# A change to a kernel

A Trainium2 kernel in raw Bass for eight cores. Each change is traced through the code before it is run; then its result is given, and at the end why.

## The inputs

From the reference program:

~~~python
D_MODEL = 2048
BATCH = 4
SEQ = 2048
DEPTH = 1
DEC_BATCH = 8
DEC_SEQ = 1
PAST_LEN = 16384
PAGE_SIZE = 128
ATT_WIDTH = D_MODEL // 2
CONV_WIDTH = D_MODEL - ATT_WIDTH
HEAD_DIM = 64
QK_DIM = 2 * HEAD_DIM
V_DIM = 2 * HEAD_DIM
N_HEADS = ATT_WIDTH // V_DIM
ROT_DIM = HEAD_DIM // 4
ROPE_THETA = 500000.0
CONV_KERNEL = 31
PLE_DIM = 256
Q_BLOCK = 128
EPS = 1e-6
D_IN = 4 * ATT_WIDTH + 3 * CONV_WIDTH
IN_SPLITS = (ATT_WIDTH, 2 * ATT_WIDTH, 3 * ATT_WIDTH, 4 * ATT_WIDTH, 4 * ATT_WIDTH + 2 * CONV_WIDTH)
NEG_INF = -1e30
def setup_inputs(seed: int = 0) -> dict:
    key = jax.random.key(seed)
    ks = jax.random.split(key, 32)
    n_pages = PAST_LEN // PAGE_SIZE
    n_used = DEC_BATCH * n_pages
    n_pool = n_used + n_used // 4
    f32 = jnp.float32
    nrm = lambda k, shp, sc: jax.random.normal(k, shp, f32) * sc
    perm = jax.random.permutation(ks[0], n_pool)[:n_used]
    return {
        "x_prompt": nrm(ks[1], (BATCH, SEQ, D_MODEL), 1.0),
        "x_sample": nrm(ks[2], (DEC_BATCH, DEC_SEQ, D_MODEL), 1.0),
        "p_prompt": nrm(ks[3], (DEPTH, BATCH, SEQ, PLE_DIM), 1.0),
        "p_sample": nrm(ks[4], (DEPTH, DEC_BATCH, DEC_SEQ, PLE_DIM), 1.0),
        "cache_k": nrm(ks[5], (DEPTH, n_pool, PAGE_SIZE, N_HEADS, QK_DIM), 1.0),
        "cache_v": nrm(ks[6], (DEPTH, n_pool, PAGE_SIZE, N_HEADS, V_DIM), 1.0),
        "state_conv": nrm(ks[7], (DEPTH, DEC_BATCH, CONV_KERNEL - 1, CONV_WIDTH), 1.0),
        "page_table": perm.reshape(DEC_BATCH, n_pages).astype(jnp.int32),
        "w_in": nrm(ks[8], (DEPTH, D_MODEL, D_IN), D_MODEL ** -0.5),
        "g_norm": 1.0 + nrm(ks[9], (DEPTH, D_MODEL), 0.02),
        "lam_q1": nrm(ks[10], (DEPTH, HEAD_DIM), 0.1),
        "lam_k1": nrm(ks[11], (DEPTH, HEAD_DIM), 0.1),
        "lam_q2": nrm(ks[12], (DEPTH, HEAD_DIM), 0.1),
        "lam_k2": nrm(ks[13], (DEPTH, HEAD_DIM), 0.1),
        "g_subln": 1.0 + nrm(ks[14], (DEPTH, V_DIM), 0.02),
        "w_dw": nrm(ks[15], (DEPTH, CONV_KERNEL, CONV_WIDTH), CONV_KERNEL ** -0.5),
        "b_dw": nrm(ks[16], (DEPTH, CONV_WIDTH), 0.02),
        "g_cln": 1.0 + nrm(ks[17], (DEPTH, CONV_WIDTH), 0.02),
        "b_cln": nrm(ks[18], (DEPTH, CONV_WIDTH), 0.02),
        "w_pw": nrm(ks[19], (DEPTH, CONV_WIDTH, CONV_WIDTH), CONV_WIDTH ** -0.5),
        "w_out": nrm(ks[20], (DEPTH, ATT_WIDTH + CONV_WIDTH, D_MODEL), (ATT_WIDTH + CONV_WIDTH) ** -0.5),
        "g_ple": 1.0 + nrm(ks[21], (DEPTH, D_MODEL), 0.02),
        "w_pg": nrm(ks[22], (DEPTH, D_MODEL, D_MODEL), D_MODEL ** -0.5),
        "w_ple": nrm(ks[23], (DEPTH, PLE_DIM, D_MODEL), PLE_DIM ** -0.5),
        "g_final": 1.0 + nrm(ks[24], (D_MODEL,), 0.02),
    }
~~~

## The kernel

This version passes the check below. Parts that the changes do not touch are left out, as marked.

~~~python
import math
import numpy as np
import concourse.bass as bass
import concourse.mybir as mybir
from concourse.bass_utils import run_bass_kernel_spmd
F32 = mybir.dt.float32
BF16 = mybir.dt.bfloat16
I32 = mybir.dt.int32
ALU = mybir.AluOpType
AF = mybir.ActivationFunctionType
AX = mybir.AxisListType
D = 2048
S = 1024
OWN = 1145
# ... lines 15 to 21 left out
CON, U, C, W, X, G, Q = 0, 10752, 47392, 80160, 112992, 162144, 195168
SBUF_END = 212832
NORM = ((0, 382), (382, 382), (764, 381), (0, 342), (342, 342), (684, 340))
TOK_Q = ((0, 382), (382, 382), (764, 261))
TOK_C = ((0, 342), (342, 342), (684, 340))
TOK_G = ((0, 512), (512, 512), (1024, 121))
TOK = ((0, 342), (342, 342), (684, 341))
class Sig:
# ... lines 30 to 35 left out
    def mark(self, *key):
        self.value += self.step
        self.counted[key] = self.value
        return self.sem, self.step
    def also(self, *key):
        self.counted[key] = self.value
    def at(self, *key):
        return (self.sem, 1) if self.table is None else (self.sem, self.table[key])
# ... lines 44 to 46 left out
def attention_pieces():
    rows, pieces = [], []
    for r in range(128):
# ... lines 50 to 52 left out
        mine = []
# ... lines 54 to 58 left out
def emit(table):
    nc = bass.Bass("TRN2", target_bir_lowering=False)
    sigs = {}
    def sig(name, step=1):
        sigs[name] = Sig(nc, name, table, step)
        return sigs[name]
    def din(name, shape, dtype=F32):
        return nc.dram_tensor(name, list(shape), dtype, kind="ExternalInput").ap()
    def dout(name, shape, dtype=F32):
        return nc.dram_tensor(name, list(shape), dtype, kind="ExternalOutput").ap()
# ... lines 69 to 77 left out
    cache_v2 = din("cache_v2", [1280 * 64, 2048])
# ... lines 79 to 108 left out
    def at(name, off, shape, dtype=F32):
        return nc.alloc_sbuf_tensor_at(name, list(shape), dtype, offset=SBUF0 + off)
# ... lines 111 to 124 left out
    wdw = con("wdw", [128, 8, 31])
    vecs = con("vecs", [128, 3, 8])
# ... lines 127 to 132 left out
    idx = con("idx", [128, 64], I32)
# ... lines 134 to 137 left out
    mx = con("mx", [128, 16])
# ... lines 139 to 147 left out
    pS = at("pS", fill[0] - 4160, [128, 130 * 16], BF16)
    odn = at("odn", fill[0] - 4160, [48, 512])
    uT = at("uT", U, [128, 16, OWN], BF16)
# ... lines 151 to 171 left out
    vst2 = [at(f"vst2{i}", W + 16384 + 1024 * i, [128, 256]) for i in range(4)]
# ... lines 173 to 176 left out
    osb = [at(f"osb{i}", C + 16384 + 2080 * i, [128, 2, 2, 129]) for i in range(2)]
    onb = at("onb", C + 20544, [128, 2, 128], BF16)
    gat = [at(f"gat{i}", C + 21056 + 512 * i, [128, 2, 128], BF16) for i in range(2)]
    sgb = [at(f"sgb{i}", C + 22080 + 2048 * i, [128, 512]) for i in range(2)]
    acc = at("acc", C + 26176, [128, S])
# ... lines 182 to 192 stand in the diff
    mu = at("mu", LN0, [128, 1026])
    var = at("var", LN0 + 4128, [128, 1026])
    cen = [at(f"cen{i}", LN0 + 8256 + 4128 * i, [128, 1026]) for i in range(2)]
    sqb = [at(f"sqb{i}", LN0 + 16512 + 2080 * i, [128, NTOK], BF16) for i in range(2)]
    gcT = at("gcT", U, [128, 8, NTOK], BF16)
    WF = (U + 16416, U + 24608, C, C + 8192, C + 16384, C + 24576, W + 24576, W + 32768)
    wf = [at(f"wf{i}", WF[i], [128, 16, 256], BF16) for i in range(8)]
    wple = at("wple", W + 16384, [128, 2, 2048], BF16)
    pTb = at("pTb", W, [128, 2, NTOK], BF16)
    fsq = [at(f"fsq{i}", W + 4128 + 2752 * i, [128, 4, 342], BF16) for i in range(2)]
    frs = [at(f"frs{i}", W + 9632 + 1376 * i, [128, 342]) for i in range(2)]
    fsg = [at(f"fsg{i}", W + 12384 + 1376 * i if i < 2 else U + 34848, [128, 342]) for i in range(3)]
    ps = nc.alloc_psum_tensor("ps", [128, 8, 512], F32)
    mm = sig("matmuls_done")
    ac = sig("act_done")
    vd = sig("dve_done")
    po = sig("pool_done")
    const_in = sig("const_in", 16)
    x_in = [[sig(f"x_in{i}{p}", 16) for p in range(4)] for i in range(2)]
    slab_in = [sig(f"slab_in{i}", 16) for i in range(3)]
    rows_in = sig("rows_in", 16)
    hist_in = sig("hist_in", 16)
    turn_in = [sig(f"turn_in{i}", 16) for i in range(2)]
    head_out = [sig(f"head_out{i}", 16) for i in range(2)]
    rot_rows = sig("rot_rows", 16)
    rot_in = sig("rot_in", 16)
    ks_out = sig("ks_out", 16)
    rot_out = sig("rot_out", 16)
    g_in = sig("g_in", 16)
    v_out = [sig(f"v_out{i}", 16) for i in range(4)]
    ga_out = [sig(f"ga_out{i}", 16) for i in range(6)]
# ... lines 224 to 230 stand in the diff
    e2_in = sig("e2_in", 16)
    def act_step(key, out, in_, func, **kw):
        act.activation(out=out, in_=in_, func=func, **kw).then_inc(*ac.mark(*key))
    Q_ORDER = [(h, k) for k in range(3) for h in range(2)] + [(h, k) for h in range(2, 8) for k in range(3)]
    GQ = {hk: g for g, hk in enumerate(Q_ORDER)}
    GK, GGA, GV = 24, 72, 120
    def slot(n):
        return n % 3 if n < 20 else n % 2
# ... lines 239 to 242 left out
    def sp_b():
# ... lines 244 to 267 left out
        for oc in range(16):
            for k, (t0, N) in enumerate(TOK):
                j = 3 * oc + k
                sp.wait_ge(*ac.at("ev", GGA + j))
                sp.dma_start(out=scr_gates[oc, :, t0:t0 + N], in_=gst[j % 6][:, 0:N]).then_inc(*ga_out[j % 6].mark(j))
# ... lines 273 to 307 left out
    def sp_x(i):
        t0, N = NORM[i]
        if i >= 2:
            sp.wait_ge(*vd.at("norm", i - 2))
        for p in range(4):
            sp.dma_start(out=xb[i % 2][:, 4 * p:4 * p + 4, 0:N], in_=x_norm[i][:, 4 * p:4 * p + 4, :]).then_inc(
# ... lines 314 to 335 left out
        for half in range(2):
# ... lines 337 to 341 left out
    def sp_rot(J):
        batch = J // 4 if J < 8 else 2 + (J - 8) // 8
        r0 = 64 * (batch % 2)
        sp.wait_ge(*po.at("ra", batch))
        sp.wait_ge(*po.at("rb", batch))
# ... lines 347 to 350 left out
        for half in range(2):
# ... lines 352 to 358 left out
        for half in range(2):
# ... lines 360 to 364 left out
    def pool_slab(n):
        if n >= 3:
            pool.wait_ge(*mm.at("slab", n - 2 if n >= 22 else 18 if n == 20 else 19 if n == 21 else n - 3))
        src = w_in_sl[n] if n < 28 else w_pw_sl[n - 28]
        pool.dma_start(out=wb[slot(n)][:], in_=src).then_inc(*slab_in[slot(n)].mark(n))
    def pool_keys(j0, j1):
        for j in range(j0, j1):
# ... lines 372 to 375 left out
            pool.indirect_dma_start(out=kc[j % 2][:], out_offset=None, in_=cache_k2[:, :],
                                    in_offset=bass.IndirectOffsetOnAxis(ap=idx[:, j:j + 1], axis=0)).then_inc(*k_in[j % 2].mark(j))
    def pool_rot(batch):
# ... lines 379 to 381 left out
        last = (2, 3) if batch == 0 else (6, 7) if batch == 1 else (14, 15) if batch == 2 else (22, 23)
# ... lines 383 to 388 left out
        pool.tensor_tensor(out=t, in0=a, in1=s, op=ALU.mult).then_inc(*po.mark("as", batch))
        pool.tensor_tensor(out=w, in0=b, in1=s, op=ALU.mult).then_inc(*po.mark("bs", batch))
        pool.wait_ge(*po.at("as", batch))
        pool.tensor_tensor(out=a, in0=a, in1=c, op=ALU.mult).then_inc(*po.mark("ac", batch))
        pool.wait_ge(*po.at("bs", batch))
        pool.tensor_tensor(out=b, in0=b, in1=c, op=ALU.mult).then_inc(*po.mark("bc", batch))
# ... lines 395 to 428 left out
    def group(g, rows, n, lhs, rhs, kc_):
        if g >= 6:
            pe.wait_ge(*ac.at("ev", g - 6))
        for c in range(kc_):
            ins = pe.matmul(ps[0:rows, bank(g), 0:n], lhs(c), rhs(c), start=(c == 0), stop=(c == kc_ - 1))
        ins.then_inc(*mm.mark("g", g))
    def w_tile(n, j):
        return lambda c: wb[slot(n)][:, c * 256 + j * 128:c * 256 + (j + 1) * 128]
    def x_cols(t, t0, n):
        return lambda c: t[:, c, t0:t0 + n]
    def pe_sums(i):
        for p in range(4):
# ... lines 441 to 443 left out
            for c in range(4):
                ins = pe.matmul(ps[:, 6 + i % 2, 0:NORM[i][1]], onesb[:], sq[p % 2][:, c, 0:NORM[i][1]], start=(p == 0 and c == 0),
# ... lines 446 to 476 left out
        for oc in range(16):
# ... lines 478 to 506 left out
        t0, n = TOK_Q[k]
# ... lines 508 to 529 left out
    def act_rot(batch):
        n = 64 if batch < 2 else 128
        for half in range(2):
            act.wait_ge(*po.at("rb" if half else "ra", batch))
            if half == 0:
                act.wait_ge(*po.at("rb", batch))
            act_step(("ro", batch, half), ro[half][0:n, 0:S], rr[batch][half][0:n, 0:S], AF.Copy, scale=0.125 if batch < 2 else 1.0)
    def act_ga(oc):
        for k, (t0, n) in enumerate(TOK):
# ... lines 539 to 593 left out
        for oc in range(16):
# ... lines 595 to 598 left out
    def dve_norm(i):
        t0, n = NORM[i]
# ... lines 601 to 604 left out
        for c in range(16):
            ins = dve.scalar_tensor_tensor(out=dst[:, c, t0:t0 + n], in0=xb[i % 2][:, c, 0:n], scalar=gn[:, c:c + 1],
                                           in1=rstd[i % 2][:, 0:n], op0=ALU.mult, op1=ALU.mult)
        ins.then_inc(*vd.mark("norm", i))
    def dve_consts():
        dve.wait_ge(*const_in.at("all"))
        for j in range(64):
            ins = dve.tensor_scalar(out=idx[:, j:j + 1], in0=ptT[:], scalar1=64.0, scalar2=float(j), op0=ALU.mult, op1=ALU.add)
        ins.then_inc(*vd.mark("idx"))
# ... lines 614 to 616 left out
        dve.tensor_reduce(out=lam[:, 0:2], in_=lamt[:], axis=AX.X, op=ALU.add).then_inc(*vd.mark("lam2"))
        dve.tensor_scalar(out=gsub[:], in0=gsub[:], scalar1=1.0 - LAM_INIT, scalar2=None, op0=ALU.mult).then_inc(*vd.mark("gsub"))
    def dve_lam():
# ... lines 620 to 622 left out
        dve.tensor_scalar(out=lam[:, 2:3], in0=lam[:, 2:3], scalar1=LAM_INIT, scalar2=None, op0=ALU.add).then_inc(*vd.mark("lam4"))
        dve.wait_ge(*vd.at("lam4"))
        dve.tensor_scalar(out=lam[:, 3:4], in0=lam[:, 2:3], scalar1=-1.0, scalar2=None, op0=ALU.mult).then_inc(*vd.mark("lam5"))
        dve.scalar_tensor_tensor(out=coef[:], in0=sel[:, 9:10], scalar=lam[0:48, 2:3], in1=sel[:, 8:9], op0=ALU.mult,
                                 op1=ALU.add).then_inc(*vd.mark("lam"))
    def dve_rot_row(key, row, r):
# ... lines 629 to 642 left out
        dve.tensor_tensor(out=x2, in0=x2, in1=t1, op=ALU.add).then_inc(*vd.mark("rot", key))
        dve.wait_ge(*vd.at("rot", key))
    def dve_keys():
        dve.wait_ge(*rows_in.at("qrep"))
        dve_rot_row("q", qrep[:, 0:1024], 128)
        dve.wait_ge(*po.at("sSelf"))
        for j in range(65):
# ... lines 650 to 659 left out
            dve.tensor_reduce(out=sS[0:r, 2 * j:2 * j + n, :], in_=kq.rearrange("p t (j d) -> p t j d", d=64), axis=AX.X,
                              op=ALU.add).then_inc(*vd.mark("dk", j))
        dve.wait_ge(*vd.at("dk", 64))
        dve.tensor_reduce(out=mx[:], in_=sS[:].rearrange("p t j -> p j t"), axis=AX.X, op=ALU.max).then_inc(*vd.mark("mx"))
# ... lines 664 to 678 left out
    pe_b()
    act_b()
    dve_b()
    ROWS, PIECES = attention_pieces()
    NP = len(PIECES)
# ... lines 684 to 690 stand in the diff
    KEYS = [0]
    for _, _, w in PIECES:
        KEYS.append(KEYS[-1] + w)
    def share(s):
# ... lines 695 to 734 stand in the diff
        if NUMBER[i] >= 2:
            before = BY_NUMBER[NUMBER[i] - 2]
            pe.wait_ge(*(ac if before[0] == "glu" and before[3] == 0 else vd).at(*before))
    def score_view(s, w):
# ... lines 739 to 741 left out
    def sp_att():
# ... lines 743 to 745 left out
        for b in range(32):
            qt, h = b // 4, 2 * (b % 4)
            if b >= 2:
                sp.wait_ge(*vd.at("turn", b - 2))
            sp.dma_start(out=gat[b % 2][:], in_=scr_gates[h:h + 2, :, qt * 128:(qt + 1) * 128].rearrange("h p t -> p h t")).then_inc(
                *gat_in[b % 2].mark(b))
            if b == 24:
                sp.wait_ge(*vd.at("glu", 7, 2, 1))
                sp.dma_start(out=gcT[:], in_=scr_gates[8:16].rearrange("h p t -> p h t")).then_inc(*gc_in.mark("gc"))
# ... lines 755 to 769 stand in the diff
            if oc != DVE_TILES[0]:
                dve.wait_ge(*vd.at("conv", DVE_TILES[DVE_TILES.index(oc) - 1]))
            dve.tensor_scalar(out=av, in0=gT[:, oc, :, 0:256], scalar1=wdw[:, oc, 0:1], scalar2=vecs[:, 0, oc:oc + 1], op0=ALU.mult,
                              op1=ALU.add).then_inc(*vd.mark("tap", oc, 0))
        elif j < 31:
            dve.wait_ge(*vd.at("tap", oc, j - 1))
            dve.scalar_tensor_tensor(out=av, in0=gT[:, oc, :, j:j + 256], scalar=wdw[:, oc, j:j + 1], in1=av, op0=ALU.mult,
                                     op1=ALU.add).then_inc(*vd.mark("tap", oc, j))
# ... lines 778 to 814 stand in the diff
                        pool.dma_start(out=vself[:], in_=o_vs).then_inc(*vs_in.mark("row"))
                        for f in range(2):
                            pool.dma_start(out=wf[f][:].rearrange("p c n -> p (c n)"), in_=w_out_sl[f]).then_inc(*wf_in[f].mark("out"))
            b = BATCH.get(s - 5)
            if b is not None:
# ... lines 820 to 822 left out
                pool.tensor_tensor(out=t0, in0=t0, in1=orl[:, b % 2, :, 0:1].to_broadcast([128, 2, 128]), op=ALU.mult).then_inc(
                    *po.mark("o0", b))
                pool.tensor_tensor(out=t1, in0=t1, in1=orl[:, b % 2, :, 1:2].to_broadcast([128, 2, 128]), op=ALU.mult).then_inc(
                    *po.mark("o1", b))
                pool.wait_ge(*po.at("o1", b))
                pool.tensor_tensor(out=t0, in0=t0, in1=t1, op=ALU.add).then_inc(*po.mark("od", b))
                pool.wait_ge(*po.at("od", b))
                pool.tensor_tensor(out=t1, in0=t0, in1=t0, op=ALU.mult).then_inc(*po.mark("osq", b))
            b = BATCH.get(s - 8)
            if b is not None:
                pool.wait_ge(*ac.at("orr", b))
                if b > 0:
# ... lines 835 to 842 stand in the diff
        if s >= 2:
            pe.wait_ge(*ac.at("exp", s - 2))
        q = qT[64 * m:64 * m + 64, h, qt * 128:(qt + 1) * 128]
        for k in range(-(-w // 512)):
            b, s0 = 2 * (s % 2) + k, c0 + 512 * k
            s1 = min(s0 + 512, c0 + w)
            for a0, a1, key0 in ((s0, min(s1, nctx), 0), (max(s0, nctx), s1, S - nctx)):
                if a0 < a1:
                    ctx_end, own_end = a1 == nctx and key0 == 0, a1 == n
                    ins = pe.matmul(ps[:, b, a0 - s0:a1 - s0], q, kT[64 * m:64 * m + 64, h, key0 + a0:key0 + a1], start=True,
                                    stop=not (ctx_end or own_end))
                    if ctx_end:
                        ins = pe.matmul(ps[:, b, nctx - 256 - s0:nctx - s0], identb[:], maskc[:], start=False, stop=True)
                    if own_end:
                        ins = pe.matmul(ps[:, b, n - 128 - s0:n - s0], identb[:], maskt[:], start=False, stop=True)
        ins.then_inc(*mm.mark("S", s))
    def pe_turn(k):
# ... lines 860 to 863 left out
        for j in range(w // 128):
            ins = pe.transpose(turn_view[:, j, :], pb[r % 3][:, c0 + j * 128:c0 + (j + 1) * 128], identb[:])
        ins.then_inc(*mm.mark("T", k))
    def pe_values(k):
        r, c0, w = PIECES[k]
        qt, h, m, n, nctx, _ = ROWS[r]
        pe.wait_ge(*ac.at("aT", k))
        if m == 0 and c0 == 0 and r >= 2:
            pe.wait_ge(*ac.at("o", r // 2 - 1))
        for j in range(w // 128):
            key = c0 + j * 128
# ... lines 875 to 881 stand in the diff
            pe.transpose(dense_view(i, 16, 128), mx[:], identf[:]).then_inc(*mm.mark("mx"))
# ... lines 883 to 936 stand in the diff
        for s in ROWS[r][5]:
            c0, w = PIECES[s][1:]
            act.wait_ge(*vd.at("nm", r))
# ... lines 940 to 963 stand in the diff
                act.wait_ge(*mm.at("PV", ENDS[u]))
                if b >= 2:
                    act.wait_ge(*po.at("onb", b - 2))
                act_step(("o", u), osb[b % 2][:, u % 2], ps[:, 5, 0:258].rearrange("p (m d) -> p m d", m=2), AF.Copy)
            if 1 <= s < NP + 1:
                k = s - 1
                w = PIECES[k][2] // 128
# ... lines 971 to 973 left out
                act_step(("aT", k), aT[k % 2][:, 0:w, :], turn_view[:, 0:w, :], AF.Copy)
            b = BATCH.get(s - 7)
# ... lines 976 to 980 left out
    def dve_peak(s):
        r, c0, w = PIECES[s]
        mine = ROWS[r][5]
        i = r % 3
        dve.wait_ge(*mm.at("S", s))
        if r >= 3:
            dve.wait_ge(*ac.at("exp", ROWS[r - 3][5][-1]))
        out = nm[:, i:i + 1] if len(mine) == 1 else smx[:, i, s - mine[0]:s - mine[0] + 1]
        dve.tensor_reduce(out=out, in_=score_view(s, w), axis=AX.X, op=ALU.max, negate=True).then_inc(*vd.mark("nm", r))
        vd.also("nmp", r)
        if len(mine) > 1 and s == mine[-1]:
            dve.wait_ge(*vd.at("nmp", r))
            dve.tensor_reduce(out=nm[:, i:i + 1], in_=smx[:, i, :], axis=AX.X, op=ALU.min).then_inc(*vd.mark("nm", r))
    def dve_extra(i):
        if i[0] == "mx":
            dve.wait_ge(*mm.at("mx"))
            dve.tensor_reduce(out=mxd[:, 16:17], in_=dense_view(i, 16, 128), axis=AX.X, op=ALU.max).then_inc(*vd.mark("pk"))
# ... lines 998 to 1000 left out
        elif i[0] == "peak":
            dve.wait_ge(*mm.at("peak"))
            dve.memset(pS[:, 2064:2080], 0.0).then_inc(*vd.mark("pad"))
            dve.tensor_tensor(out=sS[:], in0=sS[:], in1=dense_view(i, 128, 16).unsqueeze(1).to_broadcast([128, 129, 16]),
                              op=ALU.subtract).then_inc(*vd.mark("peak"))
        elif i[0] == "glu" and i[3] == 1:
            _, oc, k, _ = i
            n = TOK_G[k][1]
            a, g = dense_view(i, 128, n), sgb[(3 * oc + k) % 2]
            if i[1:3] == (0, 0):
# ... lines 1011 to 1018 stand in the diff
                dve.tensor_tensor(out=gT[:, oc, 2 * k:2 * k + 2, 30:286], in0=a.rearrange("p (i t) -> p i t", i=2),
                                  in1=g[:].rearrange("p (i t) -> p i t", i=2), op=ALU.mult).then_inc(*vd.mark(*i))
            else:
                dve.tensor_tensor(out=hist[:, oc, 30:31], in0=a[:, 0:1], in1=g[:, 0:1], op=ALU.mult)
                dve.tensor_tensor(out=gT[:, oc, :, 0:30], in0=a[:, 1:121].rearrange("p (i t) -> p i t", i=4),
                                  in1=g[:, 1:121].rearrange("p (i t) -> p i t", i=4), op=ALU.mult).then_inc(*vd.mark(*i))
        elif i[0] == "turn":
            b = i[1]
            qt, h = b // 4, 2 * (b % 4)
            dve.wait_ge(*mm.at("turn", b))
            dve.wait_ge(*gat_in[b % 2].at(b))
            dve.scalar_tensor_tensor(out=oT[:, h:h + 2, qt * 128:(qt + 1) * 128],
                                     in0=dense_view(i, 128, 512).bitcast(BF16)[:, 0:256].rearrange("p (h t) -> p h t", h=2), scalar=gsub[:],
                                     in1=gat[b % 2][:], op0=ALU.mult, op1=ALU.mult).then_inc(*vd.mark("turn", b))
        elif i[0] == "val":
            dve.wait_ge(*(mm.at("dvself") if i[1] == 31 else mm.at("dv", 2 * i[1] + 1)))
            if i[1] == 0:
                dve.tensor_copy(out=dacc[:], in_=dense_view(i, 64, 512)).then_inc(*vd.mark("val", 0))
            else:
# ... lines 1038 to 1049 stand in the diff
                dve.wait_ge(*ac.at("o", 2 * b + 1))
                dve.reciprocal(out=orl[:, b % 2], in_=osb[b % 2][:, :, :, 128]).then_inc(*vd.mark("rO", b))
                dve.wait_ge(*vd.at("rO", b))
                dve.tensor_scalar(out=orl[:, b % 2, :, 1], in0=orl[:, b % 2, :, 1], scalar1=lam[:, 3:4], scalar2=None,
                                  op0=ALU.mult).then_inc(*vd.mark("rL", b))
            b = BATCH.get(s - 7)
            if b is not None:
                dve.wait_ge(*po.at("osq", b))
                dve.tensor_reduce(out=orr[:, b % 2, :], in_=osb[b % 2][:, :, 1, 0:128], axis=AX.X, op=ALU.add).then_inc(
                    *vd.mark("ssq", b))
            if s == 12:
                dve.tensor_reduce(out=lsum[:], in_=pS[:, 0:2064].rearrange("p (t j) -> p j t", j=16), axis=AX.X, op=ALU.add).then_inc(
# ... lines 1062 to 1064 left out
    def pool_tail():
        pool.wait_ge(*vd.at("turn", 31))
        for f in (2, 3, 4):
            pool.dma_start(out=wf[f][:].rearrange("p c n -> p (c n)"), in_=w_out_sl[f]).then_inc(*wf_in[f].mark("out"))
        for oc in range(0, 8, 2):
# ... lines 1070 to 1073 left out
            pool.tensor_tensor(out=cen[0][:, 0:NTOK], in0=cT[:, oc, 0:NTOK], in1=mu[:, 0:NTOK], op=ALU.subtract).then_inc(
# ... lines 1075 to 1078 left out
    def pe_tail():
        pe.wait_ge(*ac.at("o", 63))
        pe.wait_ge(*vd.at("turn", 31))
        for oc in range(8):
            pe.wait_ge(*ac.at("sqb", oc))
            for k, (t0, N) in enumerate(TOK):
                pe.matmul(ps[:, k, 0:N], onesb[:], cT[:, oc, t0:t0 + N], start=(oc == 0), stop=(oc == 7))
                ins = pe.matmul(ps[:, 3 + k, 0:N], onesb[:], sqb[oc % 2][:, t0:t0 + N], start=(oc == 0), stop=(oc == 7))
            ins.then_inc(*mm.mark("csum", oc))
        for half in range(2):
            ins = pe.matmul(ps[32 * half:32 * half + 16, 6, 0:1], lsum[:], onesf[:, 0:1], start=True, stop=True)
        ins.then_inc(*mm.mark("sL"))
        pe.wait_ge(*slab_in[slot(28)].at(28))
        pe.wait_ge(*slab_in[slot(29)].at(29))
        for oc in range(8):
            n = 28 + oc // 4
            wp = wb[slot(n)][:].rearrange("p (c n) -> p c n", n=512)
            for k, (t0, N) in enumerate(TOK):
# ... lines 1097 to 1101 left out
                for c in range(8):
                    ins = pe.matmul(ps[:, g % 6, 0:N], wp[:, c, (oc % 4) * 128:(oc % 4 + 1) * 128], cT[:, c, t0:t0 + N], start=(c == 0),
                                    stop=(c == 7))
                ins.then_inc(*mm.mark("pw", g))
            if oc == 1:
                pe.wait_ge(*vd.at("odn", 1))
                for h in range(8):
                    p0 = 32 * (h // 4)
                    ins = pe.matmul(ps[:, 6 + h // 4, 8 + h:9 + h], odn[p0:p0 + 16, (h % 4) * 128:(h % 4 + 1) * 128],
                                    sel[p0:p0 + 16, h:h + 1], start=True, stop=True)
                ins.then_inc(*mm.mark("os"))
# ... lines 1113 to 1115 left out
    def act_tail():
        act.wait_ge(*vd.at("cs"))
        act.wait_ge(*mm.at("PV", NP - 1))
        for oc in range(8):
# ... lines 1120 to 1123 left out
        for k, (t0, n) in enumerate(TOK):
            act_step(("mom0", k), mu[:, t0:t0 + n], ps[:, k, 0:n], AF.Copy, scale=1.0 / 1024)
            act_step(("mom", k), var[:, t0:t0 + n], ps[:, 3 + k, 0:n], AF.Copy, scale=1.0 / 1024)
        act.wait_ge(*vd.at("var"))
        act_step(("lnc",), var[:, 0:NTOK], var[:, 0:NTOK], AF.Ln, bias=epsb[:, 0:1])
        act.wait_ge(*ac.at("lnc"))
        act_step(("istd",), var[:, 0:NTOK], var[:, 0:NTOK], AF.Exp, scale=-0.5)
        for oc in range(8):
            act.wait_ge(*vd.at("cen", oc))
            act_step(("ln", oc), cT[:, oc, 0:NTOK], cen[oc % 2][:, 0:NTOK], AF.Silu, scale=vecs[:, 1, oc:oc + 1],
                     bias=vecs[:, 2, oc:oc + 1])
        act.wait_ge(*mm.at("oss"))
        act_step(("sl",), sm8[:, 2, :], ps[:, 6, 16:24], AF.Ln, scale=1.0 / 128, bias=epsb[:, 0:1])
# ... lines 1137 to 1144 stand in the diff
        dve.tensor_reduce(out=hsum[:], in_=htmp[:], axis=AX.X, op=ALU.add).then_inc(*vd.mark("hs"))
        dve.wait_ge(*vd.at("hs"))
        dve.tensor_tensor(out=cT[:, :, S], in0=hsum[:], in1=vecs[:, 0, :], op=ALU.add).then_inc(*vd.mark("cs"))
        dve.wait_ge(*mm.at("sL"))
        dve.wait_ge(*mm.at("dvself"))
        for half in range(2):
            p0, p1 = 32 * half, 32 * half + 16
            dve.reciprocal(out=scf[p0:p1, :], in_=ps[p0:p1, 6, 0:1]).then_inc(*vd.mark("srl", half))
# ... lines 1153 to 1161 left out
        for oc in range(8):
            c = cen[oc % 2][:, 0:NTOK]
            if oc % 2 == 1:
                dve.wait_ge(*(ac.at("ln", oc - 2) if oc > 1 else vd.at("var")))
                dve.tensor_tensor(out=c, in0=cT[:, oc, 0:NTOK], in1=mu[:, 0:NTOK], op=ALU.subtract).then_inc(*vd.mark("sub", oc))
                dve.wait_ge(*vd.at("sub", oc))
            else:
                dve.wait_ge(*po.at("cen", oc))
# ... lines 1170 to 1173 left out
        for oc in range(8):
# ... lines 1175 to 1199 left out
    def sp_fin():
        sp.wait_ge(*mm.at("PV", NP - 1))
        for ci, (t0, n) in enumerate(TOK):
# ... lines 1203 to 1206 left out
        for ci, (t0, n) in enumerate(TOK):
# ... lines 1208 to 1224 left out
    def pe_prod(kind, ci):
        t0, n = TOK[ci]
        for oc in range(16):
# ... lines 1228 to 1233 left out
            if k >= 4:
                (f, fc), fo = HELD[k - 4]
                pe.wait_ge(*(vd.at("h", fc, fo) if f == "out" else ac.at("sig", fc, fo)))
            if kind == "pg" and oc == 0:
                pe.wait_ge(*vd.at("u2", ci))
            for c in range(16):
                ins = pe.matmul(ps[:, k % 4, 0:n], wf[oc // 2][:, c, (oc % 2) * 128:(oc % 2 + 1) * 128], feat(c)[:, t0:t0 + n],
                                start=(c == 0), stop=(c == 15))
            ins.then_inc(*mm.mark(kind, ci, oc))
            if kind == "pg":
# ... lines 1244 to 1249 left out
                for c in range(2):
                    ins = pe.matmul(ps[:, 4 + e % 2, 0:n], wple[:, c, oc * 128:(oc + 1) * 128], pTb[:, c, t0:t0 + n], start=(c == 0),
                                    stop=(c == 1))
                ins.then_inc(*mm.mark("ple", ci, oc))
    def pe_fsum(kind, ci):
        t0, n = TOK[ci]
        s = SUMS[kind, ci]
        for p in range(4):
# ... lines 1258 to 1260 left out
            for c in range(4):
                ins = pe.matmul(ps[:, 6 + s % 2, 0:n], onesb[:], fsq[p % 2][:, c, 0:n], start=(p == 0 and c == 0),
                                stop=(p == 3 and c == 3))
            ins.then_inc(*mm.mark("fsum", s, p))
# ... lines 1265 to 1271 left out
        t0, n = TOK[ci]
# ... lines 1273 to 1296 left out
    def dve_out(ci):
        t0, n = TOK[ci]
        for oc in range(16):
# ... lines 1300 to 1303 left out
            dve.tensor_tensor(out=hv, in0=ps[:, (PRODS["out", ci] + oc) % 4, 0:n], in1=hv, op=ALU.add).then_inc(*vd.mark("h", ci, oc))
    def dve_scale(kind, ci):
        t0, n = TOK[ci]
# ... lines 1307 to 1310 left out
        for c in range(16):
# ... lines 1312 to 1314 left out
            ins = dve.scalar_tensor_tensor(out=out, in0=hv, scalar=g, in1=frs[s % 2][:, 0:n], op0=ALU.mult, op1=ALU.mult)
# ... lines 1316 to 1318 left out
        t0, n = TOK[ci]
        for oc in range(16):
# ... lines 1321 to 1351 left out
def _prep_inputs(inp):
# ... lines 1353 to 1360 left out
    slab = lambda cols, nc_: np.ascontiguousarray(cols.reshape(nc_, 128, cols.shape[1]).transpose(1, 0, 2)).reshape(128, -1)
# ... lines 1362 to 1417 left out
        for i, (t0, n) in enumerate(NORM):
            m[f"x_norm{i}"] = chunk((x_own if i < 3 else xp[b, ctx])[t0:t0 + n])
        for i, (t0, n) in enumerate(TOK):
# ... lines 1421 to 1423 left out
def _assemble(results):
# ... lines 1425 to 1427 left out
    nv = np.zeros((1, 4, 2048, 8, 128), np.float32)
# ... lines 1429 to 1437 left out
        for half in range(2):
            k[:, :, :, 8 * half:8 * half + 8] = r["o_kr"][half].T.reshape(S, 8, 2, 8)
        nk[0, b, own] = k.reshape(S, 8, 128)
        nv[0, b, own] = r["o_v"].reshape(S, 8, 128)
# ... lines 1442 to 1455 left out
~~~

## The check

Each version is built for the chip and then run in the instruction-level simulator with its race detector on. The run must end, and the outputs must be finite and agree with the reference within bounds. A version can fail by a data race, a semaphore race, a deadlock, NaN or inf, wrong values, a read of memory that it has not written, or a refusal by the build. The simulator fills memory that was never written with NaN and refuses most reads of bytes that still belong to an earlier tile.

## Change 1, to the kernel above

~~~diff
--- before.py
+++ after.py
@@ -182,11 +182,10 @@
     dacc = at("dacc", C + 30272, [64, 512])
     gT = at("gT", W + 24576, [128, 8, 4, 286], BF16)
     cT = at("cT", W + 24576, [128, 8, 1144], BF16)
-    acc2 = at("acc2", W + 42880, [128, S])
     hist = at("hist", W + 46976, [128, 8, 31])
     cvo = at("cvo", W + 47968, [128, 8, 30])
     htmp = at("htmp", 211584, [128, 8, 31])
-    vc = [at(f"vc{i}", W + 16384 + 4096 * i, [128, 2048], BF16) for i in range(2)]
+    vc = [at(f"vc{i}", (W + 16384, W + 20480, W + 42880)[i], [128, 2048], BF16) for i in range(3)]
     vself = at("vself", U + 32800, [1, 1024], BF16)
     hT = [at(f"hT{i}", X + 16384 + 21888 * i, [128, 16, TOK[i][1]]) for i in range(3)]
     LN0 = X + 16384 + 43776
@@ -224,7 +223,7 @@
     conv_out = sig("conv_out", 16)
     conv_s_out = sig("conv_s_out", 16)
     k_in = [sig(f"k_in{i}", 16) for i in range(2)]
-    c_in = [sig(f"c_in{i}", 16) for i in range(2)]
+    c_in = [sig(f"c_in{i}", 16) for i in range(3)]
     vs_in = sig("vs_in", 16)
     o_in = sig("o_in", 16)
     wf_in = [sig(f"wf_in{i}", 16) for i in range(8)]
@@ -684,7 +683,7 @@
     LAST = NP + 14
     gat_in = [sig(f"gat_in{i}", 16) for i in range(2)]
     gc_in = sig("gc_in", 16)
-    DVE_TILES, POOL_TILES = (0, 2, 3, 5, 6, 7), (1, 4)
+    DVE_TILES = tuple(range(8))
     ENDS = {u: ROWS[2 * u + 1][5][-1] for u in range(64)}
     UNIT_OUT = {ENDS[u] + 3: u for u in range(64)}
     BATCH = {ENDS[2 * b + 1]: b for b in range(32)}
@@ -695,40 +694,49 @@
         return KEYS[min(max(s, 0), NP)] / KEYS[NP]
     def extra_products():
         glu = [("glu", oc, k, ab) for oc in range(8) for k in range(3) for ab in range(2)]
-        val = [("val", i) for i in range(32)]
-        steps, number = [], {}
-        ng = nv = 0
+        number = {i: n for n, i in enumerate([("mx",), ("peak",)] + glu[0:4])}
+        end = {i: -1 for i in number}
+        order, queue, parts = list(number), [], []
+        ng, nv = 4, 0
         for s in range(LAST):
-            mine = [("mx",), ("peak",)] + glu[0:4] if s == 0 else []
-            ng = 4 if s == 0 else ng
             if s - 10 in BATCH:
-                mine.append(("turn", BATCH[s - 10]))
-            while ng < 48 and (len(mine) < 2 or s == 0) and 4 + 44 * share(s) / 0.62 >= ng:
-                mine.append(glu[ng])
+                queue.append((("turn", BATCH[s - 10]), 0))
+            while ng < 48 and 4 + 44 * share(s) / 0.62 >= ng:
+                queue += [(glu[ng], q) for q in range(4)]
                 ng += 1
-            while nv < 32 and len(mine) < 2 and s > 0 and 32 * (share(s) - 0.05) / 0.91 >= nv:
-                mine.append(val[nv])
+            while nv < 32 and s > 0 and 32 * (share(s) - 0.05) / 0.91 >= nv:
+                queue += [(("val", nv), q) for q in range(2)]
                 nv += 1
-            for i in mine:
-                number[i] = len(number)
-            steps.append(mine)
-        assert ng == 48 and nv == 32
-        return steps, number
-    EXTRA, NUMBER = extra_products()
-    STEP_OF = {i: s for s, mine in enumerate(EXTRA) for i in mine}
+            mine = []
+            budget = 9 if s >= NP else 2 if len(queue) <= 6 else 3 if len(queue) <= 10 else 4
+            while queue and s > 0 and len(mine) < budget:
+                i, q = queue[0]
+                if q == 0:
+                    if end[order[-2]] >= s or end[order[-1]] > s:
+                        break
+                    number[i] = len(order)
+                    order.append(i)
+                mine.append(queue.pop(0))
+                end[i] = s
+            parts.append(mine)
+        assert ng == 48 and nv == 32 and not queue
+        return number, end, parts
+    NUMBER, END, PARTS = extra_products()
     BY_NUMBER = {d: i for i, d in NUMBER.items()}
-    def tap_steps(tiles, a, b, halves=1):
-        taps = [(oc, j, half) for oc in tiles for half in range(halves) for j in range(32)]
+    FIRST = [i for i in NUMBER if END[i] < 0]
+    EXTRA = [[i for i in NUMBER if END[i] == s] for s in range(LAST)]
+    def tap_steps(a, b):
+        taps = [(oc, j) for oc in DVE_TILES for j in range(32)]
         out, n = [], 0
         for s in range(LAST):
             mine = []
-            while n < len(taps) and (share(s + 1) - a) / (b - a) * len(taps) > n:
+            while n < len(taps) and (share(s + 1) - a) / (b - a) * len(taps) > n and (s >= NP or ROWS[PIECES[s][0]][5][-1] == s):
                 mine.append(taps[n])
                 n += 1
             out.append(mine)
         assert n == len(taps)
         return out
-    DVE_TAPS, POOL_TAPS = tap_steps(DVE_TILES, 0.09, 0.98), tap_steps(POOL_TILES, 0.17, 0.97, 2)
+    DVE_TAPS = tap_steps(0.09, 0.985)
     def dense_view(i, rows, n):
         return ps[0:rows, 6 + NUMBER[i] % 2, 0:n]
     def dense_free(i):
@@ -755,15 +763,15 @@
                 sp.dma_start(out=o_hist, in_=hist[:]).then_inc(*conv_s_out.mark("s"))
                 sp.dma_start(out=o_convT.rearrange("(o p) t -> p o t", p=128), in_=cvo[:]).then_inc(*conv_out.mark("p"))
     def pool_value(j):
-        if j >= 2:
-            pool.wait_ge(*mm.at("dv", j - 2))
+        if j >= 3:
+            pool.wait_ge(*mm.at("dv", j - 3))
         else:
             pool.wait_ge(*ac.at("pS"))
             for i in range(32, 36):
                 pool.wait_ge(*v_out[i % 4].at(i))
-        pool.indirect_dma_start(out=vc[j % 2][:], out_offset=None, in_=cache_v2[:, :],
-                                in_offset=bass.IndirectOffsetOnAxis(ap=idx[:, j:j + 1], axis=0)).then_inc(*c_in[j % 2].mark(j))
-    def dve_tap(oc, j, half):
+        pool.indirect_dma_start(out=vc[j % 3][:], out_offset=None, in_=cache_v2[:, :],
+                                in_offset=bass.IndirectOffsetOnAxis(ap=idx[:, j:j + 1], axis=0)).then_inc(*c_in[j % 3].mark(j))
+    def dve_tap(oc, j):
         av = acc[:].rearrange("p (i t) -> p i t", i=4)
         if j == 0:
             dve.wait_ge(*vd.at("glu", oc, 2, 1))
@@ -778,37 +786,24 @@
         else:
             dve.wait_ge(*vd.at("tap", oc, 30))
             dve.tensor_copy(out=cT[:, oc, 0:S], in_=acc[:]).then_inc(*vd.mark("conv", oc))
-    def pool_tap(oc, j, half):
-        a, t = acc2[:, 0:512].rearrange("p (i t) -> p i t", i=2), acc2[:, 512:1024].rearrange("p (i t) -> p i t", i=2)
-        if j < 31:
-            g = gT[:, oc, 2 * half:2 * half + 2, j:j + 256]
-        if j == 0:
-            pool.wait_ge(*vd.at("glu", oc, 2, 1))
-            if half == 1:
-                pool.wait_ge(*po.at("half", oc, 0))
-            elif oc != POOL_TILES[0]:
-                pool.wait_ge(*po.at("half", POOL_TILES[POOL_TILES.index(oc) - 1], 1))
-            pool.tensor_scalar(out=a, in0=g, scalar1=wdw[:, oc, 0:1], scalar2=vecs[:, 0, oc:oc + 1], op0=ALU.mult, op1=ALU.add).then_inc(
-                *po.mark("tap", oc, half, 0))
-        elif j < 31:
-            pool.wait_ge(*po.at("tap", oc, half, j - 1))
-            pool.tensor_scalar(out=t, in0=g, scalar1=wdw[:, oc, j:j + 1], scalar2=None, op0=ALU.mult).then_inc(
-                *po.mark("part", oc, half, j))
-            pool.wait_ge(*po.at("part", oc, half, j))
-            pool.tensor_tensor(out=a, in0=a, in1=t, op=ALU.add).then_inc(*po.mark("tap", oc, half, j))
-        else:
-            pool.wait_ge(*po.at("tap", oc, half, 30))
-            out = cT[:, oc, 0:512] if half == 0 else cT[:, oc, 512:1024]
-            pool.tensor_copy(out=out, in_=acc2[:, 0:512]).then_inc(*po.mark("half", oc, half))
-            po.also("conv", oc)
+    def pool_glu(i):
+        _, oc, k, _ = i
+        g = sgb[(3 * oc + k) % 2][:, 0:TOK_G[k][1]]
+        pool.wait_ge(*ac.at(*i))
+        pool.tensor_scalar(out=g, in0=g, scalar1=1e30, scalar2=1.0, op0=ALU.min, op1=ALU.add).then_inc(*po.mark("glu", oc, k))
     def pool_att():
-        pool_value(0)
-        pool_value(1)
+        for i in FIRST:
+            if i[0] == "glu" and i[3] == 0:
+                pool_glu(i)
+        for j in range(3):
+            pool_value(j)
         for s in range(LAST):
             for i in EXTRA[s - 1] if s > 0 else ():
-                if i[0] == "val" and i[1] < 31:
-                    pool_value(2 * i[1] + 2)
-                    pool_value(2 * i[1] + 3)
+                if i[0] == "glu" and i[3] == 0:
+                    pool_glu(i)
+                if i[0] == "val":
+                    for j in range(2 * i[1] + 3, min(64, 2 * i[1] + 5)):
+                        pool_value(j)
                 if i[0] == "glu" and i[2:] == (2, 1):
                     pool_slab(22 + i[1])
                     if i[1] == 7:
@@ -835,8 +830,6 @@
                     pool.wait_ge(*mm.at("turn", b - 1))
                 pool.tensor_tensor(out=onb[:], in0=osb[b % 2][:, :, 0, 0:128], in1=orr[:, b % 2, :].unsqueeze(2).to_broadcast([128, 2, 128]),
                                    op=ALU.mult).then_inc(*po.mark("onb", b))
-            for tap in POOL_TAPS[s]:
-                pool_tap(*tap)
     def pe_scores(s):
         r, c0, w = PIECES[s]
         qt, h, m, n, nctx, _ = ROWS[r]
@@ -875,7 +868,7 @@
             kb = key // 128 if key < nctx else 8 + (key - nctx) // 128
             ins = pe.matmul(ps[:, 5, m * 129:(m + 1) * 129], aT[k % 2][:, j, :], vb[:, kb, h, :], start=(key == 0), stop=(key == n - 128))
         ins.then_inc(*mm.mark("PV", k))
-    def pe_extra(i):
+    def pe_small(i):
         dense_free(i)
         if i[0] == "mx":
             pe.wait_ge(*vd.at("mx"))
@@ -883,54 +876,70 @@
         elif i[0] == "peak":
             pe.wait_ge(*vd.at("mxd"))
             pe.matmul(dense_view(i, 128, 16), onesf[0:16, :], mxd[:, 0:16], start=True, stop=True).then_inc(*mm.mark("peak"))
-        elif i[0] == "glu":
-            _, oc, k, ab = i
-            n = 20 + oc
-            t0, N = TOK_G[k]
-            if k == 0 and ab == 0:
-                pe.wait_ge(*slab_in[slot(n)].at(n))
-            lhs, rhs = w_tile(n, 1 - ab), x_cols(uT, t0, N)
-            for c in range(16):
-                ins = pe.matmul(dense_view(i, 128, N), lhs(c), rhs(c), start=(c == 0), stop=(c == 15))
-            ins.then_inc(*mm.mark(*i))
-            if (k, ab) == (2, 1):
-                mm.also("slab", n)
-        elif i[0] == "turn":
+        else:
             b = i[1]
             pe.wait_ge(*po.at("onb", b))
             for j in range(2):
                 ins = pe.transpose(dense_view(i, 128, 512).bitcast(BF16)[:, 128 * j:128 * j + 128], onb[:, j, :], identb[:])
             ins.then_inc(*mm.mark("turn", b))
+    def pe_glu(i, quarter):
+        _, oc, k, ab = i
+        n = 20 + oc
+        t0, N = TOK_G[k]
+        if quarter == 0:
+            dense_free(i)
+            if k == 0 and ab == 0:
+                pe.wait_ge(*slab_in[slot(n)].at(n))
+        lhs, rhs = w_tile(n, 1 - ab), x_cols(uT, t0, N)
+        for c in range(4 * quarter, 4 * quarter + 4):
+            ins = pe.matmul(dense_view(i, 128, N), lhs(c), rhs(c), start=(c == 0), stop=(c == 15))
+        if quarter == 3:
+            ins.then_inc(*mm.mark(*i))
+            if (k, ab) == (2, 1):
+                mm.also("slab", n)
+    def pe_val(i, part):
+        if part == 0:
+            dense_free(i)
+        p, j = 6 + NUMBER[i] % 2, 2 * i[1] + part
+        last = i[1] == 31
+        pe.wait_ge(*c_in[j % 3].at(j))
+        for t in range(2):
+            for half in range(2):
+                ins = pe.matmul(ps[32 * half:32 * half + 32, p, :], pS[:, (2 * j + t) * 16:(2 * j + t + 2) * 16],
+                                vc[j % 3][:, t * 1024 + half * 512:t * 1024 + (half + 1) * 512], start=(part == 0 and t == 0),
+                                stop=(part == 1 and t == 1 and not last))
+        ins.then_inc(*mm.mark("dv", j))
+        if last and part == 1:
+            pe.wait_ge(*vs_in.at("row"))
+            for half in range(2):
+                ins = pe.matmul(ps[32 * half:32 * half + 32, p, :], pS[0:1, 2048:2080], vself[0:1, half * 512:(half + 1) * 512],
+                                start=False, stop=True)
+            ins.then_inc(*mm.mark("dvself"))
+    def pe_part(i, q):
+        if i[0] == "glu":
+            pe_glu(i, q)
+        elif i[0] == "val":
+            pe_val(i, q)
         else:
-            p = 6 + NUMBER[i] % 2
-            for j in (2 * i[1], 2 * i[1] + 1):
-                pe.wait_ge(*c_in[j % 2].at(j))
-                for t in range(2):
-                    for half in range(2):
-                        ins = pe.matmul(ps[32 * half:32 * half + 32, p, :], pS[:, (2 * j + t) * 16:(2 * j + t + 2) * 16],
-                                        vc[j % 2][:, t * 1024 + half * 512:t * 1024 + (half + 1) * 512], start=(j == 2 * i[1] and t == 0),
-                                        stop=(j == 2 * i[1] + 1 and t == 1 and i[1] < 31))
-                ins.then_inc(*mm.mark("dv", j))
-            if i[1] == 31:
-                pe.wait_ge(*vs_in.at("row"))
-                for half in range(2):
-                    ins = pe.matmul(ps[32 * half:32 * half + 32, p, :], pS[0:1, 2048:2080], vself[0:1, half * 512:(half + 1) * 512],
-                                    start=False, stop=True)
-                ins.then_inc(*mm.mark("dvself"))
+            pe_small(i)
     def pe_att():
         pe.wait_ge(*ac.at("ev", GV + 67))
-        for i in EXTRA[0]:
-            pe_extra(i)
+        for i in FIRST:
+            for q in range(4 if i[0] == "glu" else 1):
+                pe_part(i, q)
         pe.wait_ge(*o_in.at("q"))
         pe.wait_ge(*rot_in.at(3))
         for s in range(LAST):
+            mine = PARTS[s]
+            half = min([(len(mine) + 1) // 2] + [n for n, (i, q) in enumerate(mine) if q == 0])
             if s < NP:
                 pe_scores(s)
+            for part in mine[0:half]:
+                pe_part(*part)
             if 2 <= s < NP + 2:
                 pe_turn(s - 2)
-            if s > 0:
-                for i in EXTRA[s]:
-                    pe_extra(i)
+            for part in mine[half:]:
+                pe_part(*part)
             if 3 <= s < NP + 3:
                 pe_values(s - 3)
     def act_exp(r):
@@ -940,24 +949,24 @@
             if r >= 3:
                 act.wait_ge(*mm.at("T", ROWS[r - 3][5][-1]))
             act_step(("exp", s), pb[r % 3][:, c0:c0 + w], score_view(s, w), AF.Exp, bias=nm[:, r % 3:r % 3 + 1])
-    def act_sigmoid(i):
+    def act_gate(i):
         j, n = 3 * i[1] + i[2], TOK_G[i[2]][1]
         act.wait_ge(*mm.at(*i))
         if j >= 2:
             act.wait_ge(*vd.at("glu", (j - 2) // 3, (j - 2) % 3, 1))
-        act_step(i, sgb[j % 2][:, 0:n], dense_view(i, 128, n), AF.Sigmoid)
+        act_step(i, sgb[j % 2][:, 0:n], dense_view(i, 128, n), AF.Exp, scale=-1.0)
     def act_att():
         act.wait_ge(*vd.at("peak"))
         act_step(("pS",), pS[:, 0:2064], sS[:].rearrange("p t j -> p (t j)"), AF.Exp, scale=0.125)
-        for i in EXTRA[0]:
+        for i in FIRST:
             if i[0] == "glu" and i[3] == 0:
-                act_sigmoid(i)
+                act_gate(i)
         for s in range(LAST):
             if s < NP and ROWS[PIECES[s][0]][5][-1] == s:
                 act_exp(PIECES[s][0])
-            for i in EXTRA[s - 1] if s > 1 else ():
+            for i in EXTRA[s - 1] if s > 0 else ():
                 if i[0] == "glu" and i[3] == 0:
-                    act_sigmoid(i)
+                    act_gate(i)
             u = UNIT_OUT.get(s)
             if u is not None:
                 b = u // 2
@@ -1011,8 +1020,10 @@
                 dve.wait_ge(*ac.at("pS"))
                 dve.wait_ge(*ks_out.at("k"))
                 dve.wait_ge(*hist_in.at("hist"))
+            dve.wait_ge(*po.at("glu", oc, k))
+            dve.reciprocal(out=g[:, 0:n], in_=g[:, 0:n]).then_inc(*vd.mark("gate", oc, k))
+            dve.wait_ge(*vd.at("gate", oc, k))
             dve.wait_ge(*mm.at(*i))
-            dve.wait_ge(*ac.at("glu", oc, k, 0))
             if k < 2:
                 if k == 1:
                     dve.tensor_tensor(out=cvo[:, oc, :], in0=a[:, 482:512], in1=g[:, 482:512], op=ALU.mult)
@@ -1038,12 +1049,12 @@
                 dve.wait_ge(*vd.at("val", i[1] - 1))
                 dve.tensor_tensor(out=dacc[:], in0=dense_view(i, 64, 512), in1=dacc[:], op=ALU.add).then_inc(*vd.mark(*i))
     def dve_att():
-        for i in EXTRA[0]:
+        for i in FIRST:
             dve_extra(i)
         for s in range(LAST):
             if s < NP:
                 dve_peak(s)
-            for i in EXTRA[s - 1] if s > 1 else ():
+            for i in EXTRA[s - 1] if s > 0 else ():
                 dve_extra(i)
             b = BATCH.get(s - 4)
             if b is not None:
@@ -1137,8 +1148,6 @@
         act.wait_ge(*ac.at("sl"))
         act_step(("sr",), sm8[:, 2, :], sm8[:, 2, :], AF.Exp, scale=-0.5)
     def dve_tail():
-        for oc in POOL_TILES:
-            dve.wait_ge(*po.at("conv", oc))
         dve.wait_ge(*vd.at("conv", DVE_TILES[-1]))
         dve.tensor_tensor(out=htmp[:], in0=hist[:], in1=wdw[:], op=ALU.mult).then_inc(*vd.mark("hw"))
         dve.wait_ge(*vd.at("hw"))
~~~

### Trace

1. Hunks in order.
 - `acc2` goes. `vc` becomes three buffers, the third at `W + 42880`; `c_in` becomes three semaphores.
 - `DVE_TILES` covers all eight tiles; the Pool tiles go.
 - The schedule now cuts products into parts: `NUMBER`, `END`, `PARTS`, `FIRST`, `EXTRA`. Taps are issued only at row ends.
 - `pool_value` moves to modulo 3. `dve_tap` loses `half`. `pool_tap` is removed and `pool_glu` added, working on `sgb`.
 - PE's `pe_extra` is split into `pe_small`, `pe_glu` and `pe_val`, on banks 6 and 7.
 - The ACT gate becomes Exp with scale -1. DVE adds a reciprocal. `dve_tail` loses its waits on `po.at("conv", oc)`.

2. Space. A `vc` buffer is 2048 bf16, 4096 bytes. W+42880+4096 = W+46976, exactly where `hist` starts. `gT` and `cT` are 8·4·286·2 = 18304 bytes from W+24576, ending at W+42880. The new buffer takes exactly the bytes of `acc2`, so the total does not grow.

3. Earlier owner of those bytes. `acc2` was first written after `vd.at("glu", 1, 2, 1)`. `vc[2]` is first written after `ac.at("pS")` and `v_out` 32 to 35. Could something still be reading W+42880 then? `pS` follows `peak`, which follows every key product on DVE, so key buffers are finished. `ks_out` is awaited by DVE for `gT`, not by `pool_value`. The stage B declarations that would place the `ks_out` source are left out, so this remains a residual risk, with no printed line showing an overlap.

4. Value ring. The start issues j = 0, 1, 2. After val 0, `range(3, 5)` issues 3 and 4, waiting for dv 0 and dv 1. After val i come 2i+3 and 2i+4, waiting for dv 2i and 2i+1. Val 30 gives `range(63, 64)`, that is 63; val 31 gives none. All 64 are issued once. Val i needs 2i, issued after val i-2, and 2i+1, issued after val i-1. Each buffer has its own semaphore and a single DMA outstanding, as the Trainium skill's DMA page asks (one semaphore per in-flight slot). j = 5 into slot 2 waits for dv 2, which read slot 2.

5. PSUM groups. For val, `start=(part == 0 and t == 0)` fires once per half, in quadrants 0 and 1 of the bank, and the remaining matmuls accumulate. Between parts PE may run `pe_turn`, `pe_values` or scores, which do not use this bank: scores take 0 to 3 and PV takes 5, while banks 6 and 7 alternate by `NUMBER`. No other group opens in the bank, because the item two later waits in `dense_free`. The Trainium skill's PSUM page clears written bits per bank and quadrant, so a split group keeps its bits. A glu starts at c = 0 and stops at c = 15, with its mark after quarter 3.

6. Gate. ACT writes exp(-g), Pool forms min(e, 1e30)+1, and DVE takes the reciprocal: sigmoid. Pool touches only `sgb` in SBUF, legal for GPSIMD. Chain: Pool waits `ac.at(*i)`, DVE waits `po.at("glu", oc, k)`, then `vd.at("gate", oc, k)` before the multiply. The next ACT write of the same `sgb` waits for `vd` glu of j-2, after the multiply. With unit-scale gates Exp stays far from overflow.

7. Removed Pool taps. All convolution taps now run on DVE through one `acc`; tap 0 of the next tile waits for `conv` of the previous. `cT[:, oc]` covers the same 2288 bytes as `gT[:, oc]`, and `conv` waits for tap 30. `vd.at("conv", 7)` in `dve_tail` covers all eight, since `vd` counts one engine's chain. `act_tail` waits for `cs`, which follows it.

8. Does a tap wait for a later item on its own queue? Tile oc starts near share 0.09+0.112·oc; its last glu is queued near share (6·oc+1)·0.0141. Tile 0: 0.09 against 0.014; tile 1: 0.20 against 0.099; tile 7: 0.87 against 0.61. The margin is at least about 0.076 of all keys, many steps.

9. Step alignment. An item starts at s only if `end[order[-2]] < s`, so its bank is freed by consumers at step s or before. DVE at s needs `pe_scores(s)`, which PE issues before its parts. ACT's `act_exp` needs turns from at most step s-1. With `s > 0`, step 0 runs no parts; `FIRST` handles the end = -1 items on PE, ACT, Pool and DVE in matching order.

10. Does Pool now close a cycle? At batch end+8 Pool waits for `mm.at("turn", b - 1)`, and later `pool_glu` stands behind it. The turn is no longer placed at once: it enters a FIFO queue at step end(b-1)+10. With single-piece rows batches lie four steps apart, so Pool blocks at P = end(b-1)+12, two steps after queueing. Pool has by then served gates that ended by P-1. A cycle needs a glu half ending at P or later, its four-part partner, another item, and only then the turn. The turn would start at P+2 or later, four steps after queueing.

11. Size of that delay. The left-out `attention_pieces` fixes exact lengths; from the masks and 1024 own tokens, rows near 1024 keys give roughly 0.007 share a step, so about 2 glu parts, 0.5 val parts and 0.25 turn parts at most. The budget is 2, then 3 above six queued and 4 above ten. A four-step delay needs about 6 parts after P and more than 6 before, some 13 to 15 queued ahead, at which the budget is 4. Arrivals do not sustain that, though breaks lower throughput a little. Two-piece rows space batches by eight steps. The suspicion closes by estimate, not by exact count.

12. Similar check of ACT: `o` waits for `onb` of b-2, at Pool step P, while ACT is at P+1; PE can run on to the parts of P+2, so the same turn is still reachable with the delay estimated above.

13. Tail. After NP the budget is 9. The last turn enters at NP-1+10 = NP+9 and LAST is NP+14, so its consumer step exists. `pool_slab(29)` still waits for slab 27 before `vself` and `wf` overwrite `uT`.

14. Forecast. No fault is shown. The riskiest accesses are `vc[2]` in the old `acc2` bytes, guarded by `ac.at("pS")`, and the queued turn against Pool's `onb` wait, kept short by the rising budget. A pass is likeliest; a deadlock, then a race at `vc[2]`, are the alternatives.

Verdict before the run: it passes the check (chance of passing: 70 in 100).

### Result

The version passed the check. It also gave the right result on a Trainium2 chip.

## Why change 1 passed

A near version deadlocked:

~~~text
DeadlockException: Deadlock detected!
simulate(): machine quiescent with 5 timeline(s) still parked — deadlock:
  Core 0: PE waits for ACT, ACT waits for PE.
  Core 0: PE is stuck at I-7766 (EventSemaphore, just before kernel.py:895): act_done (Sem101) is 522 and must be >= 525. ACT I-14128 (Activation, kernel.py:232) would add 1, but comes 2 instructions after I-14126, where ACT is stuck; 470 more instructions would add to it.
[cut]
~~~

From that version to this one:

~~~diff
--- before.py
+++ after.py
@@ -932,5 +932,5 @@
         for s in range(LAST):
             mine = PARTS[s]
-            half = (len(mine) + 1) // 2
+            half = min([(len(mine) + 1) // 2] + [n for n, (i, q) in enumerate(mine) if q == 0])
             if s < NP:
                 pe_scores(s)
~~~

The closest call is where PE starts a new product inside step `s`. `dense_free` then waits for the consumer of the product two before; for a glu gate half that is ACT's `act_gate`, since the wait picks `ac` for `before[3] == 0`. A product that ended in step s-1 is gated in ACT's step s (`EXTRA[s - 1]`). On its in-order queue that gate stands behind the `aT` copy of step s-1, whose `k` is s-2. That copy reads the result of `pe_turn(s - 2)`, which PE issues only in step s. So a first part issued before `pe_turn(s - 2)` closes a cycle when the product two before it is a gate half that ended in step s-1.

The line `half = min([(len(mine) + 1) // 2] + [n for n, (i, q) in enumerate(mine) if q == 0])` puts every part with `q == 0` after the turn. The near version had only `(len(mine) + 1) // 2`. Its message names PE and ACT waiting on each other, `act_done` at 522 with 525 needed. It puts PE just before `kernel.py:895`, the matmul of `pe_glu`, whose only wait on `act_done` is the one in `dense_free`. Three increments fit the `aT` copy, one `exp` and the gate; that count is likely rather than certain, since on ACT the message names only an Activation issued through `act_step`, and the `aT` wait is among the left-out lines. The rule, that a wait must not precede on its queue the work its signaller needs, comes from the code and the message.

The trace in hindsight. The forecast was right. One sentence is false: step 10 says that a cycle through Pool needs a glu half that ends at P or later. A value product would do as well: `pool_value(2i+3)` follows val i on Pool's queue, so if val i ends at P or later and val i+1 stands ahead of the turn, the second part of val i+1 waits for a load behind Pool's wait for that turn. The estimate of step 11 does not cover this route. Step 9 came nearest to deciding the case: it shows that `end[order[-2]] < s` places the consumer at step s or before. It counts the turns that `act_exp` needs, but leaves out the `aT` copy, which needs `pe_turn(s - 2)` of the same step, and it does not examine the `half` line, so the real risk was left open. Steps 10 to 12 treat another cycle, through Pool's wait for `turn`; steps 10 and 11 close it by estimate over the left-out `attention_pieces`. Step 3 rests on left-out declarations for `W + 42880`. The pass settles both doubts for this build.

To carry over. When a product is cut into parts placed around other work on one queue, check for each part that carries a wait whether the engine it waits for must first get something this queue issues later in the same step.
